# A change to a kernel

A Trainium2 kernel in raw Bass. Each change is traced through the code before it is run; then its result is given, and at the end why.

## The inputs

From the reference program:

~~~python
D_MODEL = 1024
BATCH = 1
SEQ = 256
DEPTH = 2
GRID_W = 64
ROPE_THETA = 10000.0
EPS = 1e-6
Q_BLOCK = 128
MLA_HEADS = 8
MLA_Q_LORA = 256
MLA_KV_LORA = 128
MLA_NOPE = 64
MLA_ROPE = 32
MLA_V = 64
MLA_QK = MLA_NOPE + MLA_ROPE
GQA_HEADS = 8
GQA_KV_HEADS = 2
GQA_HEAD_DIM = 64
POOL_WINDOWS = (2, 4, 8, 16)
POOL_GROUPS = 4
POOL_GROUP = 128
POOL_WIDTH = POOL_GROUPS * POOL_GROUP
N_BRANCH = 3
MLA_OUT = MLA_HEADS * MLA_V
GQA_OUT = GQA_HEADS * GQA_HEAD_DIM
D_FF = 2816
CONV_W = 3
IN_SIZES = (MLA_Q_LORA, MLA_KV_LORA, MLA_ROPE,
            GQA_HEADS * GQA_HEAD_DIM, GQA_KV_HEADS * GQA_HEAD_DIM, GQA_KV_HEADS * GQA_HEAD_DIM,
            POOL_WIDTH, N_BRANCH * D_MODEL)
IN_WIDTH = (MLA_Q_LORA + MLA_KV_LORA + MLA_ROPE
            + (GQA_HEADS + 2 * GQA_KV_HEADS) * GQA_HEAD_DIM
            + POOL_WIDTH + N_BRANCH * D_MODEL)
PLE_DIM = 256
HEAD_DIM = 64
DIFF_HEADS = 4
DSA_HEADS = 8
IDX_HEADS = 8
IDX_DIM = 64
TOPK_MAX = 256
N_GROUPS = 4
D_EXPERT = 256
def setup_inputs(seed=0):
    out = dict(first_inputs(seed))
    for name, value in second_inputs(seed + 1).items():
        if name != "x":
            out[name + "_2"] = value
    return out
def setup_inputs(seed=0):
    import zlib
    import numpy as np
    out = dict(_drawn_inputs(seed))
    spreads = {}
    factors = {'mla_q_norm_g': 2.944,
     'mla_q_head_g': 2.921,
     'mla_k_head_g': 2.713,
     'gqa_q_head_g': 3.018,
     'gqa_k_head_g': 2.96,
     'ffn_conv_b': 2.801,
     'diff_subln_g_2': 8.0,
     'ln1_g_2': 2.866,
     'ln1_b_2': 2.937,
     'b_route_group_2': 8.0,
     'b_route_expert_2': 8.0,
     'ln2_g_2': 3.539,
     'ln2_b_2': 3.038}
    for name, (base, spread) in spreads.items():
        noise = np.random.default_rng([zlib.crc32(name.encode()), seed]).standard_normal(out[name].shape)
        drawn = base * np.exp(spread * noise) if base else spread * noise
        out[name] = __import__('jax').numpy.asarray(drawn.astype(out[name].dtype))
    for name, factor in factors.items():
        out[name] = (out[name] * factor).astype(out[name].dtype)
    return out
~~~

## The kernel

This version passes the check below. Parts that the changes do not touch are left out, as marked.

~~~python
from contextlib import ExitStack
import numpy as np
import concourse.bass as bass
from concourse import mybir
F32 = mybir.dt.float32
F32R = mybir.dt.float32r
I32 = mybir.dt.int32
ACT = mybir.ActivationFunctionType
ALU = mybir.AluOpType
AX_X = mybir.AxisListType.X
P = 128
S = 256
T = S // P
D = 1024
KD = D // P
DEPTH = 2
# ... lines 17 to 34 left out
N_G, E_G, D_E = 4, 8, 256
N_E = N_G * E_G
ALPHA = (2 * DEPTH) ** 0.25
# ... lines 38 to 44 left out
CHUNK = 2048
FFN_TURN = (6, 2, (1, 1, 2, 2, 0, 0))
WINDOW_TURN = (24, 15, (4, 4, 1, 10, 0, 0))
# ... lines 48 to 59 left out
class Chain:
    def __init__(self, eng, done):
        self.eng, self.done, self.n, self.i, self.per = eng, done, 0, None, 0
    def __call__(self, ins):
        self.n += 1
        ins.then_inc(self.done, 1)
        self.eng.wait_ge(self.done, later(self.n, self.i, self.per))
# ... lines 67 to 72 left out
class Lots:
    def __init__(self, order, filled, drained):
        count = [0] * len(filled)
        self.filled_s, self.drained_s, self.use = filled, drained, {}
        for name, lot in order:
            self.use[name] = (lot, count[lot])
            count[lot] += 1
    def claim(self, pe, name, i=None, per=0):
        self.wait_before(pe, name, i, per)
        return self.use[name][0]
    def filled(self, name):
        return self.filled_s[self.use[name][0]]
    def drained(self, name):
        return self.drained_s[self.use[name][0]]
    def wait_filled(self, eng, name, i=None, per=0):
        lot, n = self.use[name]
        eng.wait_ge(self.filled_s[lot], later(n + 1, i, per))
        return lot
    def wait_before(self, eng, name, i=None, per=0):
        lot, n = self.use[name]
        if n:
            eng.wait_ge(self.drained_s[lot], later(n, i, per))
    def wait_drained(self, eng, name, i=None, per=0):
        lot, n = self.use[name]
        eng.wait_ge(self.drained_s[lot], later(n + 1, i, per))
class Stream:
    def __init__(self, K, L, names, widths, ends, loads, turn, free_after, wide_from=None, fourth=None,
                 by_pool=()):
        self.K, self.L, self.names, self.width, self.ends = K, L, names, widths, ends
        self.turn_chunks, self.turn_used, self.turn_lots = turn
        self.free_after, self.fourth = free_after, fourth
        self.at = {n: j for j, n in enumerate(names) if n}
        self.loads = loads
        self.landed, self.ready, self.used, self.before = {}, {}, {}, {}
        self.raw_slot, self.raw_free = {}, {}
        slot, last, ready, used = [0] * (RING + 1), [None] * RING, 0, 0
# ... lines 109 to 136 left out
    def wait_used(self, eng, name, i=None):
        if name in self.ends:
            lot = self.L.use[self.ends[name]][0]
            self.L.wait_filled(eng, self.ends[name], i, self.turn_lots[lot])
        else:
            eng.wait_ge(self.K.sig["chunk_used"], later(self.used[name], i, self.turn_used))
# ... lines 143 to 145 left out
    def split_hi(self, act, name, i=None):
        K, r, n = self.K, self.slot(name), self.columns(name)
        act.wait_ge(self.arrived(name), later(self.landed[name], i, 16 * self.turn_chunks // self.ring))
        for other in self.free_after.get(name, [self.before[name]] if self.before[name] else []):
            if other in self.at:
                self.wait_used(act, other, i)
            else:
                self.L.wait_filled(act, other, i, self.turn_lots[self.L.use[other][0]])
        act.activation(K.hi[:, r, 0:n], self.raw(name)[:, 0:n], ACT.Copy).then_inc(K.sig["hi_ready"], 1)
    def split_lo(self, dve, name, i=None):
        K, r, n = self.K, self.slot(name), self.columns(name)
# ... lines 157 to 159 left out
    def hi_to(self, act, name, n=0):
        while self.next_hi <= min(self.at[name] + n, len(self.names) - 1):
            if self.names[self.next_hi]:
                self.split_hi(act, self.names[self.next_hi])
            self.next_hi += 1
    def lo_to(self, dve, name, n=0):
        while self.next_lo <= min(self.at[name] + n, len(self.names) - 1):
            chunk = self.names[self.next_lo]
            if chunk and chunk not in self.by_pool:
                self.lo_in_order(dve, chunk, self.names[self.next_lo - 1] in self.by_pool)
            self.next_lo += 1
# ... lines 171 to 177 left out
    def parts(self, pe, name, i=None):
        K, r = self.K, self.slot(name)
        pe.wait_ge(K.sig["lo_ready"], later(self.ready[name], i, self.turn_chunks))
        return K.hi[:, r, :], K.lo[:, r, :]
    def done(self, last, name):
        if name not in self.ends:
            last.then_inc(self.K.sig["chunk_used"], 1)
def mm3(pe, out, a, b, start, stop):
    pe.matmul(out, a[0], b[0], start=start, stop=False)
    pe.matmul(out, a[0], b[1], start=False, stop=False)
    return pe.matmul(out, a[1], b[0], start=False, stop=stop)
# ... lines 189 to 191 left out
        self.sig = Signals(nc, ctx)
# ... lines 193 to 202 left out
        self.ps = [ctx.enter_context(nc.psum_tensor(f"lot{n}", [P, 2, 512], F32)) for n in range(4)]
        self.landed = [self.sig[f"landed{r}"] for r in range(RING + 1)]
        self.filled = [self.sig[f"filled{n}"] for n in range(6)]
        self.drained = [self.sig[f"drained{n}"] for n in range(6)]
# ... lines 207 to 211 left out
    def over(self, name, shape, offset, dtype=F32):
        return self.nc.alloc_sbuf_tensor_at(name, shape, dtype, offset=offset)
def token_product(K, ST, pe, out, xT, name, start, stop, k0, kn, n, tiles=range(T), c0=0, cn=None, i=None):
    w = [v[:, 0:kn * n].rearrange("p (k c) -> p k c", k=kn) for v in ST.parts(pe, name, i)]
    cn = n if cn is None else cn
    for t in tiles:
        for k in range(kn):
            last = mm3(pe, out(t), [v[:, k0 + k, t * P:(t + 1) * P] for v in xT],
                       [v[:, k, c0:c0 + cn] for v in w], start and k == 0, stop and k == kn - 1)
    return last
def project(K, L, ST, pe, name, chunks, n, xT, kn=4, turned=()):
    lot = L.claim(pe, name)
    for c, chunk in enumerate(chunks):
        for half in turned[c:c + 1] if len(chunks) > 1 else turned:
            L.wait_drained(pe, half)
        last = token_product(K, ST, pe, lambda t: K.ps[lot][:, t, 0:n], xT, chunk, c == 0, c == len(chunks) - 1,
                             c * kn, kn, n)
        ST.done(last, chunk)
    last.then_inc(L.filled(name), 1)
def transpose_x(K, L, pe, src, names, normed=None):
# ... lines 232 to 234 left out
        lot = L.claim(pe, name)
# ... lines 236 to 241 left out
def flat(ap):
    return ap.rearrange("p a b -> p (a b)")
def act_hi(K, L, act, name, dst, src=None):
    lot = L.wait_filled(act, name)
    act.activation(dst, flat(K.ps[lot][:, :, :]) if src is None else src(lot), ACT.Copy)\
       .then_inc(K.sig[f"hi_{name}"], 1)
def dve_lo(K, L, dve, name, dst, hi, src=None):
    lot = L.use[name][0]
    dve.wait_ge(K.sig[f"hi_{name}"], 1)
    dve.tensor_tensor(dst, flat(K.ps[lot][:, :, :]) if src is None else src(lot), hi.bitcast(F32),
                      ALU.subtract).then_inc(L.drained(name), 1)
class Attention:
    def __init__(self, K, L, tag, units, q, k, v, scale, p, pt, mask=None, out=None, norms=None):
        self.K, self.L, self.tag, self.units = K, L, tag, units
# ... lines 256 to 260 left out
    def lots(tag, units, then=None, begun=False, out=3):
        order = [] if begun else [(f"{tag}S0", 0), (f"{tag}S1", 1)]
# ... lines 263 to 271 left out
        lot = self.L.claim(pe, f"{self.tag}S{u}")
# ... lines 273 to 280 left out
        K, L, tag = self.K, self.L, self.tag
# ... lines 282 to 309 left out
        K = self.K
# ... lines 311 to 365 left out
        K, L, tag = self.K, self.L, self.tag
# ... lines 367 to 371 left out
        lot = L.use[f"{tag}S{u}"][0]
# ... lines 373 to 382 left out
        K, L, tag = self.K, self.L, self.tag
# ... lines 384 to 401 left out
    def maxima(self, dve, link, u, last_turned=None):
        K, L, tag = self.K, self.L, self.tag
        neg = K.stat[:, 208:216].rearrange("p (b n) -> p b n", b=2)
        top = K.stat[:, 216:220]
        lot = L.wait_filled(dve, f"{tag}S{u}")
# ... lines 407 to 431 left out
    def dve(self, dve, link, then=None, begun=False):
        K, L, tag = self.K, self.L, self.tag
# ... lines 434 to 463 left out
def ffn_lots(steps):
    order = [("H0", 0)]
# ... lines 466 to 498 left out
        lot = L.claim(pe, f"H{e}", i, 1)
        for bank, name in enumerate((f"G{e}", f"U{e}")):
# ... lines 501 to 523 left out
def ffn_act(K, L, ST, act, steps, first, second, wait_full, h_hi, tail):
    def high(e, i):
        wait_full(e, i)
        act.activation(h_hi[:, e % 2, :, :], K.h[:, :, :], ACT.Copy).then_inc(K.sig["h_hi"], 1)
# ... lines 528 to 587 left out
        last = dve.bn_stats(stats[:, t, c, :], K.x[:, t, c * 512:(c + 1) * 512])
    link(last)
def moments(K, dve, link):
    stats = K.stat[:, 176:200].rearrange("p (t c n) -> p t c n", t=T, c=2)
    both = K.stat[:, 226:230].rearrange("p (t n) -> p t n", t=T)
    for t in range(T):
        last = dve.bn_aggr(both[:, t, :], stats[:, t, :, :])
# ... lines 595 to 618 left out
def moments_of(K, dve, link, t):
    both = K.stat[:, 226:230].rearrange("p (t n) -> p t n", t=T)
    link(dve.bn_aggr(both[:, t, :], K.stat[:, 176:200].rearrange("p (t c n) -> p t c n", t=T, c=2)[:, t, :, :]))
    return both[:, t, 0:1], both[:, t, 1:2]
def stats_of(K, dve, t, c):
    stats = K.stat[:, 176:200].rearrange("p (t c n) -> p t c n", t=T, c=2)
    return dve.bn_stats(stats[:, t, c, :], K.x[:, t, c * 512:(c + 1) * 512])
# ... lines 626 to 637 left out
def transpose_tile(K, L, pe, src, name, t, normed):
    lot = L.claim(pe, name)
    dst = flat(K.ps[lot][:, :, :])
    for k in range(KD):
        if k % 4 == 0:
            pe.wait_ge(normed, 2 * t + k // 4 + 1)
        last = pe.transpose(dst[:, k * P:(k + 1) * P], src[:, t, k * P:(k + 1) * P], K.ident[:, :])
    last.then_inc(L.filled(name), 1)
def by_feature(K, lot):
    return flat(K.ps[lot][:, :, :]).rearrange("p (k s) -> p k s", k=KD)
# ... lines 648 to 667 left out
        K.base = K.floor
# ... lines 669 to 672 left out
        def over(name, shape, at, dtype=F32, off=0):
            return K.over("one_" + name, shape, o[at] + off, dtype)
        KB = 1024
        self.hT_hi = tile("hT_hi", [P, KD, S], F32R)
# ... lines 677 to 710 left out
def block_one(K, M, layer):
    nc, A, sig, st = K.nc, K.A, K.sig, K.stat
    names = ONE_CHUNKS + ffn_chunks(FF_STEPS)
    order = [("xT0", 0), ("xT1", 1), ("lat", 2), ("gkv", 3), ("gq", 0), ("cT", 1), ("q0", 2), ("q1", 3), ("kv0", 0),
# ... lines 715 to 723 left out
    L = Lots(order, K.filled, K.drained)
    ST = Stream(K, L, names, ONE_WIDTHS, ONE_ENDS | ffn_ends(FF_STEPS), {}, FFN_TURN, {},
                by_pool=())
    K.h = M.conv[:, 1, :, :]
    hT = (M.hT_hi, M.hT_lo)
# ... lines 729 to 777 left out
    with nc.Block() as block:
# ... lines 779 to 802 left out
        def _(pe):
# ... lines 804 to 820 left out
            for name, chunk, n, k0, kn in (("q", "uq", MLA_H * MLA_QK, 0, 2), ("kv", "ukv", MLA_H * 2 * HD, 2, 1)):
                for t in range(T):
                    lot = L.claim(pe, f"{name}{t}")
                    for bank in range(2):
                        c0, cn = bank * 512, min(512, n - bank * 512)
                        last = token_product(K, ST, pe, lambda t: K.ps[lot][:, bank, 0:cn], cT, chunk, True, True,
                                             k0, kn, n, tiles=(t,), c0=c0, cn=cn)
# ... lines 828 to 944 left out
            def branch_m(c, t):
                if t == 0:
                    L.claim(pe, f"bm{c}")
                token_product(K, ST, pe, lambda t: K.ps[c][:, t, :], (M.mT_hi, M.mT_lo), f"bm{c}", True, True, 0, 4, 512,
                              tiles=(t,)).then_inc(L.filled(f"bm{c}") if t else sig["bm_first"], 1)
# ... lines 950 to 958 left out
            def out_part(c, k, t):
                return token_product(K, ST, pe, lambda t: K.ps[(3, 0)[t]][:, c, :], hT, f"wo{c}{k}", k == 0, k == 1,
                                     4 * k, 4, 512, tiles=(t,))
# ... lines 962 to 974 left out
            L.wait_drained(pe, "mT1")
            out_part(0, 1, 0)
            out_part(1, 1, 0).then_inc(L.filled("wot0"), 1)
# ... lines 978 to 980 left out
            out_part(1, 1, 1).then_inc(L.filled("wot1"), 1)
# ... lines 982 to 986 left out
        def _(act):
# ... lines 988 to 994 left out
            def take(name, dst, part=None, rows=P):
                lot = L.wait_filled(act, name)
                src = flat(K.ps[lot][:, :, :])[0:rows, :] if part is None else part(K.ps[lot])
                act.activation(dst, src, ACT.Copy).then_inc(L.drained(name), 1)
# ... lines 999 to 1129 left out
        def _(dve):
            link = Chain(dve, sig["dve_chain"])
            def take(name, dst, part=None, rows=P):
                lot = L.wait_filled(dve, name)
                src = flat(K.ps[lot][:, :, :])[0:rows, :] if part is None else part(K.ps[lot])
                dve.tensor_copy(dst, src).then_inc(L.drained(name), 1)
# ... lines 1136 to 1238 left out
            def branch_tile(name, b, c, t):
                L.wait_filled(dve, f"{name}{c}t{t}")
                gate = M.gates[:, t, b * D + c * 512:b * D + (c + 1) * 512]
                out = merged[:, t, c * 512:(c + 1) * 512]
                if name == "bp":
                    mul(out, K.ps[3][:, 1, :], gate).then_inc(L.drained(f"{name}{c}t{t}"), 1)
                    return
                mul(gate, K.ps[3][:, 1, :], gate).then_inc(L.drained(f"{name}{c}t{t}"), 1)
# ... lines 1247 to 1297 left out
            def merge_m(c, t):
# ... lines 1299 to 1302 left out
                gate = M.gates[:, t, c * 512:(c + 1) * 512]
# ... lines 1304 to 1310 left out
                dve.tensor_tensor(out, out, gate, ALU.add).then_inc(sig["merged"], 1)
# ... lines 1312 to 1320 left out
            def add_out(t):
                lot = L.wait_filled(dve, f"wot{t}")
                dve.tensor_tensor(K.x[:, t, :], K.x[:, t, :], flat(K.ps[lot][:, :, :]), ALU.add)\
                   .then_inc(L.drained(f"wot{t}"), 1)
                L.wait_drained(dve, f"wot{t}")
                stats_of(K, dve, t, 0)
                link(stats_of(K, dve, t, 1))
            def add_halves(t):
                lot = L.use[f"wot{t}"][0]
                for c in range(2):
                    if c == 0:
                        ST.wait_used(dve, "wo01")
                    else:
                        L.wait_filled(dve, f"wot{t}")
# ... lines 1335 to 1338 left out
                    else:
                        ins.then_inc(L.drained(f"wot{t}"), 1)
                        L.wait_drained(dve, f"wot{t}")
# ... lines 1342 to 1372 left out
            def add(e, i, t):
                return dve.tensor_tensor(K.x[:, t, :], K.x[:, t, :],
                                         flat(K.ps[L.use[f"Y{e}t{t}"][0]][:, :, :]), ALU.add)
            def last_step():
                e = FF_STEPS - 1
                lot = L.use[f"H{e}"][0]
# ... lines 1379 to 1398 left out
        @block.gpsimd
        def _(pool):
# ... lines 1401 to 1407 stand in the diff
            "bd0": "bd0t1", "bd1": "bd1", "bs0": "bs0", "bs1": "bs1"}
TWO_ENDS |= {f"{n}1": n for n in ("iq", "dq", "dk", "sq", "sk", "dv", "sv")}
TWO_ENDS |= {f"g{g}b": f"g{g}t1" for g in range(4)}
TWO_COLUMNS = {"dq": C_DQ, "dk": C_DK, "dv": C_DV, "sq": C_SQ, "sk": C_SK, "sv": C_SV, "iq": C_IQ}
class TwoTiles:
    def __init__(self, K):
        K.base = K.floor
# ... lines 1415 to 1418 left out
        def over(name, shape, at, dtype=F32, off=0):
            return K.over("two_" + name, shape, o[at] + off, dtype)
# ... lines 1421 to 1423 left out
        self.hT_hi = tile("hT_hi", [P, KD, S], F32R)
        self.hT_lo = tile("hT_lo", [P, KD, S], F32R)
        self.x_before = over("x_before", [P, T, D], "hT_hi")
# ... lines 1427 to 1434 left out
        self.sT_hi = over("sT_hi", [P, 4, S], "dqT", F32R)
        self.sT_lo = over("sT_lo", [P, 4, S], "dkT", F32R)
# ... lines 1437 to 1442 stand in the diff
        self.pgate = over("pgate", [P, 2, T, 512], "dkT")
        self.tmp = tile("tmp", [P, T, D])
# ... lines 1445 to 1449 left out
        self.xg_hi = over("xg_hi", [P, KD, N_G * P], "gates", F32R)
        self.xg_lo = over("xg_lo", [P, KD, N_G * P], "p", F32R)
        self.slot_r = over("slot", [P, T, (N_G + 1) * P], "pr", F32R, 18 * KB)
        self.slot = self.slot_r[:, :, :].bitcast(F32)
        self.x_hi = over("x_hi", [P, T, D], "pr", F32R)
        self.x_lo = over("x_lo", [P, T, D], "tmp", F32R)
        self.slotT = over("slotT", [P, N_G * S], "pr", off=23 * KB)
# ... lines 1457 to 1461 left out
        self.act = over("act", [P, 2, D_E], "score")
# ... lines 1463 to 1473 left out
        self.xw_hi = over("xw_hi", [P, KD, P], "tmp", F32R, 4 * KB)
        self.xw_lo = tile("xw_lo", [P, KD, P], F32R)
        self.tri = tile("tri", [P, 2 * P])
        self.slots = tile("slots", [P, P])
        self.weight = tile("weight", [P, N_E])
        self.over_f = tile("over_f", [P, 8])
        self.over = tile("over", [P, 2], I32)
# ... lines 1481 to 1484 left out
    nc, A, sig, st = K.nc, K.A, K.sig, K.stat
# ... lines 1486 to 1524 left out
        K, L = self.K, self.L
# ... lines 1526 to 1532 left out
        K = self.K
# ... lines 1534 to 1568 left out
def window_lots(tag):
    order = []
# ... lines 1571 to 1577 left out
class Windows:
    def __init__(self, K, M, L, ST, source):
        self.K, self.M, self.L, self.ST, self.source = K, M, L, ST, source
# ... lines 1581 to 1586 left out
        ST = self.ST
# ... lines 1588 to 1592 left out
        K, M, ST = self.K, self.M, self.ST
# ... lines 1594 to 1602 left out
    def hidden_all(self, pe, tag, e, i):
        self.L.claim(pe, f"H{e}{tag}", i, 4)
        self.hidden(pe, tag, e, 0, i)
        self.hidden(pe, tag, e, 1, i)
    def pe(self, pe, tag, i):
        K, M, L, ST = self.K, self.M, self.L, self.ST
        for e in range(E_G):
            more = e + 1 < E_G or tag == "a"
            if more:
                if e + 1 == E_G:
                    pe.wait_ge(K.sig["xw_hi"], later(2, i, 1))
                    pe.wait_ge(K.sig["xw_lo"], later(2, i, 1))
# ... lines 1615 to 1639 left out
        lot = self.L.claim(pe, name, i, WINDOW_TURN[2][self.L.use[name][0]])
# ... lines 1641 to 1644 left out
    def act(self, act, tag, i):
        K, M, L, ST = self.K, self.M, self.L, self.ST
        for e in range(E_G):
# ... lines 1648 to 1652 left out
            act.activation(M.act[:, 0, :], K.ps[lot][:, 0, 0:D_E], ACT.Silu).then_inc(K.sig["silu"], 1)
            if tag == "a" and e + 1 == E_G:
                act.activation(M.xw_hi[:, :, :], M.xg_hi[:, :, bass.ds(i * P + P, P)].bitcast(F32), ACT.Copy)\
                   .then_inc(K.sig["xw_hi"], 1)
# ... lines 1657 to 1660 left out
            act.activation(flat(M.h_hi[:, :, :]), K.ps[3][:, 0, 0:D_E], ACT.Copy).then_inc(K.sig["h_hi"], 1)
        if tag == "a":
            ST.split_hi(act, "G1a", i + 1)
            ST.split_hi(act, "U1a", i + 1)
        L.wait_filled(act, f"Y{tag}", i, 1)
        act.activation(M.y[:, 0:512], K.ps[2][:, 0, :], ACT.Copy).then_inc(K.sig["y_half"], 1)
    def dve(self, dve, tag, i, first, n):
        K, M, L, ST = self.K, self.M, self.L, self.ST
        for e in range(E_G):
# ... lines 1670 to 1674 left out
            lot = L.use[self.lot_of(tag, e)][0]
            dve.scalar_tensor_tensor(M.act[:, 1, :], K.ps[lot][:, 1, 0:D_E], M.weight[:, bass.ds(first + e, 1)],
                                     M.act[:, 0, :], ALU.mult, ALU.mult).then_inc(K.drained[lot], 1)
# ... lines 1678 to 1684 stand in the diff
            ST.split_lo(dve, f"D{e}{tag}", i)
            dve.wait_ge(K.sig["h_hi"], later(n * E_G + e + 1, i, E_G))
            dve.tensor_tensor(flat(M.h_lo[:, :, :]), K.ps[3][:, 0, 0:D_E], flat(M.h_hi[:, :, :]).bitcast(F32),
                              ALU.subtract).then_inc(L.drained(f"T{e}{tag}"), 1)
        if tag == "a":
            ST.split_lo(dve, "G1a", i + 1)
            ST.split_lo(dve, "U1a", i + 1)
        dve.wait_ge(K.sig["y_half"], later(n + 1, i, 1))
        dve.tensor_copy(M.y[:, 512:D], K.ps[2][:, 1, :]).then_inc(L.drained(f"Y{tag}"), 1)
    def add(self, dve, name, t, i):
        lot = self.L.wait_filled(dve, name, i, WINDOW_TURN[2][self.L.use[name][0]])
# ... lines 1696 to 1721 left out
        last = dve.scalar_tensor_tensor(x, x, mean, g[:, h * 512:(h + 1) * 512], ALU.subtract, ALU.mult)
# ... lines 1723 to 1729 left out
def block_two(K, M, layer):
    nc, A, sig, st = K.nc, K.A, K.sig, K.stat
    names = TWO_CHUNKS + ["G0a", "U0a"] + window_chunks("a") + window_chunks("z") + \
        ["G0b", "U0b"] + window_chunks("b")
    order = [("xT0", 0), ("xT1", 1), ("iq", 2), ("ik", 3), ("dq", 0), ("dk", 1), ("sq", 2), ("iqT", 3), ("ikT", 0),
             ("sk", 1), ("I0", 2), ("I1", 3), ("I2", 2), ("I3", 3), ("dv", 0), ("dqT", 3), ("dkT", 2),
             ("sv", 1), ("skT", 3), ("sqT", 2)]
# ... lines 1737 to 1749 stand in the diff
    pair = lambda tile: lambda u, h: tile[h * HD:(h + 1) * HD, u, :]
    over_two = lambda m: m[:, :, :].unsqueeze(1).to_broadcast([P, 2, T, S])
    da = DiffAttention(K, L, "da", DIFF_H, q=pair(M.dqT), k=pair(M.dkT),
# ... lines 1753 to 1757 left out
    def source(name):
# ... lines 1759 to 1768 left out
        if name[:2] == "pg":
            return square(A["w_ple_gate_2"][layer], int(name[2]), int(name[3]))
        if name == "wple":
# ... lines 1772 to 1781 left out
    W = Windows(K, M, L, ST, expert_source)
    last_turn = N_G - 2
    with nc.Block() as block:
# ... lines 1785 to 1809 left out
                for at, tile, src, s in (("wo00", M.ln_g, "ln1_g_2", "n1_gain"), ("wo00", M.ln_b, "ln1_b_2", "n1_gain"),
                                         ("wo10", M.ln2_g, "ln2_g_2", "n2_gain"), ("wo10", M.ln2_b, "ln2_b_2", "n2_gain")):
# ... lines 1812 to 1822 left out
        def _(pe):
            def both(*names):
                for n in names:
                    L.wait_drained(pe, n)
# ... lines 1827 to 1874 left out
            def branch_first(t):
                L.claim(pe, f"bd0t{t}")
                token_product(K, ST, pe, lambda t: K.ps[3][:, 1, :], (M.yT_hi, M.yT_lo), "bd0", True, True, 0, 4, 512,
                              tiles=(t,)).then_inc(L.filled(f"bd0t{t}"), 1)
# ... lines 1879 to 1926 left out
            token_product(K, ST, pe, lambda t: K.ps[2][:, t, :], (M.yT_hi, M.yT_lo), "bd1", True, True, 0, 4, 512)\
                .then_inc(L.filled("bd1"), 1)
            def branch_s(c, t):
                lot = L.use[f"bs{c}"][0]
                if t == 0:
                    L.claim(pe, f"bs{c}")
                token_product(K, ST, pe, lambda t: K.ps[lot][:, t, :], (M.sT_hi, M.sT_lo), f"bs{c}", True, True, 0, 4, 512,
                              tiles=(t,)).then_inc(L.filled(f"bs{c}") if t else sig["bs_first"], 1)
# ... lines 1935 to 1943 left out
            def out_part(c, k, t):
                return token_product(K, ST, pe, lambda t: K.ps[(2, 1)[t]][:, c, :], hT, f"wo{c}{k}", k == 0, k == 1,
                                     4 * k, 4, 512, tiles=(t,))
            both("saO3")
# ... lines 1948 to 1950 left out
            both("bd0t1")
            turn_merged(0)
            branch_s(1, 1)
            L.claim(pe, "wot0")
            L.claim(pe, "wot1")
            both("mT0")
            out_part(0, 0, 0)
# ... lines 1958 to 1983 stand in the diff
            tri, ones = M.tri[:, 0:P], M.tri[:, P:2 * P]
            out = K.ps[lot]
            pe.matmul(out[:, 0, 0:N_G], tri, hot[:, 0, :], start=True, stop=True)
            pe.matmul(out[:, 0, N_G:2 * N_G], ones, hot[:, 0, :], start=True, stop=False)
# ... lines 1988 to 1999 stand in the diff
                lot = L.claim(pe, f"xg{j}")
                for kk in range(2):
                    k = 2 * j + kk
                    for t in range(T):
                        for x in (M.x_hi, M.x_lo):
                            last = pe.matmul(K.ps[lot][:, kk, :], x[:, t, k * P:(k + 1) * P],
# ... lines 2006 to 2011 stand in the diff
                    at = (w * T + t) * P
                    last = pe.transpose(flat(K.ps[lot][:, :, :])[:, at:at + P], M.slot[:, t, w * P:(w + 1) * P],
                                        K.ident[:, :])
            last.then_inc(L.filled("slotT"), 1)
            lot = L.claim(pe, "weight")
            for w in range(N_G):
                for t in range(T):
# ... lines 2019 to 2029 stand in the diff
            L.wait_drained(pe, "Yz", last_turn, 1)
            pe.wait_ge(sig["back"], N_G + 1)
            for t in range(T):
                W.give_back(pe, f"S{t}f", t, last_turn)
            with pe.If(W.overflow(pe) > 0):
                lot = L.claim(pe, "more", last_turn, 4)
                for k in range(KD):
                    for t in range(T):
                        last = pe.matmul(flat(K.ps[lot][:, :, :])[:, k * P:(k + 1) * P],
                                         M.x_before[:, t, :].rearrange("p (q k) -> p k q", k=KD)[:, k, :], M.slot[:, t, N_G * P:], start=t == 0,
# ... lines 2040 to 2050 left out
                W.hidden_all(pe, "b", 0, last_turn)
                W.pe(pe, "b", last_turn)
                L.wait_drained(pe, "Yb", last_turn, 1)
                for t in range(T):
                    W.give_back(pe, f"S{t}g", t, last_turn)
        @block.scalar
        def _(act):
            def take(name, dst, part=None, func=ACT.Copy):
                lot = L.wait_filled(act, name)
                src = flat(K.ps[lot][:, :, :]) if part is None else part(K.ps[lot])
                act.activation(dst, src, func).then_inc(L.drained(name), 1)
            def whole(ps):
# ... lines 2063 to 2134 left out
            act_hi(K, L, act, "yT", flat(M.yT_hi[:, :, :]))
# ... lines 2136 to 2142 left out
            ST.hi_to(act, "wo00")
            act_hi(K, L, act, "mT0", flat(M.hT_hi[:, 0:4, :]))
            ST.hi_to(act, "wo10")
# ... lines 2146 to 2179 stand in the diff
            W.act(act, "z", last_turn)
            with act.If(W.overflow(act) > 0):
                lot = L.wait_filled(act, "more", last_turn, 4)
                act.activation(flat(M.xw_hi[:, :, :]), flat(K.ps[lot][:, :, :]), ACT.Copy).then_inc(sig["more_hi"], 1)
                lot = L.wait_filled(act, "turned", last_turn, 10)
                act.activation(M.back[:, :], K.ps[lot][:, 0, 0:S], ACT.Copy).then_inc(sig["turned_hi"], 1)
                ST.split_hi(act, "G0b", last_turn)
                ST.split_hi(act, "U0b", last_turn)
                W.act(act, "b", last_turn)
            root_act(K, act, "n2")
        @block.vector
        def _(dve):
            link = Chain(dve, sig["dve_chain"])
            def tt(out, a, b, op):
                return dve.tensor_tensor(out, a, b, op)
            def take(name, dst, part=None):
                lot = L.wait_filled(dve, name)
                dve.tensor_copy(dst, flat(K.ps[lot][:, :, :]) if part is None else part(K.ps[lot]))\
                   .then_inc(L.drained(name), 1)
            cos, sin = M.rot[:, :, 0:8], M.rot[:, :, 8:16]
            dve_lo(K, L, dve, "xT0", flat(M.hT_lo[:, 0:4, :]), flat(M.hT_hi[:, 0:4, :]))
            dve_lo(K, L, dve, "xT1", flat(M.hT_lo[:, 4:8, :]), flat(M.hT_hi[:, 4:8, :]))
# ... lines 2202 to 2204 left out
            take("ik", M.pr[:, :, C_IK:C_GA], lambda ps: ps[:, :, 0:HD + IDX_H])
# ... lines 2206 to 2208 left out
            link(tt(prod, lam[:, :, 0, :], lam[:, :, 1, :], ALU.mult))
# ... lines 2210 to 2311 left out
            tt(ya, ya, over_heads(M.sub[:, :], DIFF_H, P), ALU.mult).then_inc(sig["ya_normed"], 1)
# ... lines 2313 to 2330 left out
            tt(merged[:, :, 512:D], K.ps[lot][:, :, :], M.gates[:, :, 512:D], ALU.mult).then_inc(L.drained("bd1"), 1)
            L.wait_drained(dve, "bd0t1")
            L.wait_drained(dve, "bd1")
            def merge_s(c, t):
                lot = L.use[f"bs{c}"][0]
# ... lines 2336 to 2339 left out
                gate = M.gates[:, t, D + c * 512:D + (c + 1) * 512]
                out = merged[:, t, c * 512:(c + 1) * 512]
                ins = tt(gate, K.ps[lot][:, t, :], gate, ALU.mult)
# ... lines 2343 to 2347 left out
                tt(out, out, gate, ALU.add).then_inc(sig["merged"], 1)
            merge_s(0, 0)
            merge_s(0, 1)
            ST.lo_to(dve, "wo00")
            merge_s(1, 0)
            dve_lo(K, L, dve, "mT0", flat(M.hT_lo[:, 0:4, :]), flat(M.hT_hi[:, 0:4, :]))
            merge_s(1, 1)
            ST.lo_to(dve, "wo10")
# ... lines 2356 to 2375 stand in the diff
            low_tile(1)
            ST.lo_to(dve, "pg01")
            lot = L.wait_filled(dve, "rt")
            tt(M.logit[:, :, :], K.ps[lot][:, :, 0:N_ROUTE],
               M.route_b[:, :].unsqueeze(1).to_broadcast([P, T, N_ROUTE]), ALU.add).then_inc(L.drained("rt"), 1)
            L.wait_drained(dve, "rt")
            def first_of(out, v, top, index, n, signal="dve_chain"):
                small = M.r[:, 7, :, 0:n]
                link(tt(small, v, top.to_broadcast([P, T, n]), ALU.is_equal))
# ... lines 2385 to 2387 left out
                last = tt(out, small, st[:, 146:148].unsqueeze(2).to_broadcast([P, T, n]), ALU.is_equal)
# ... lines 2389 to 2400 left out
            tt(M.r[:, 0, :, 0:N_G], g, top.to_broadcast([P, T, N_G]), ALU.subtract).then_inc(sig["group_shift"], 1)
# ... lines 2402 to 2404 left out
            link(tt(r32, e, hot.unsqueeze(3).to_broadcast([P, T, N_G, E_G]), ALU.mult))
# ... lines 2406 to 2408 left out
            tt(pe_, el, top.to_broadcast([P, T, E_G]), ALU.subtract).then_inc(sig["expert_shift"], 1)
# ... lines 2410 to 2413 left out
            link(tt(one, one, two, ALU.add))
# ... lines 2415 to 2417 left out
            link(tt(one, one, pe_, ALU.mult))
            link(dve.tensor_reduce(st[:, 150:152], one, AX_X, ALU.add))
            link(tt(st[:, 148:150], st[:, 148:150], st[:, 150:152], ALU.mult))
            link(dve.reciprocal(st[:, 148:150], st[:, 148:150]))
            link(tt(one, one, st[:, 148:150].unsqueeze(2).to_broadcast([P, T, E_G]), ALU.mult))
            ST.lo_to(dve, "pg10")
            lot = L.wait_filled(dve, "rank")
            link(tt(small4, K.ps[lot][:, 0, 0:T * N_G].rearrange("p (t g) -> p t g", t=T), hot, ALU.mult))
            dve.tensor_scalar(M.over_f[:, 0:N_G], K.ps[lot][:, 1, 0:N_G], float(P), None, ALU.is_gt)\
                .then_inc(L.drained("rank"), 1)
            L.wait_drained(dve, "rank")
            link(dve.tensor_reduce(st[:, 160:162], small4, AX_X, ALU.add))
            link(dve.tensor_scalar(st[:, 162:164], st[:, 160:162], float(P), None, ALU.subtract))
            for t in range(T):
                for w in range(N_G):
                    dve.tensor_scalar(M.slot_r[:, t, w * P:(w + 1) * P], M.slots[:, :], st[:, 160 + t:161 + t],
                                      hot[:, t, w:w + 1], ALU.is_equal, ALU.mult)
# ... lines 2435 to 2442 stand in the diff
                          M.x_hi[:, t, :].rearrange("p (k q) -> p k q", k=KD).bitcast(F32), ALU.subtract)
            last.then_inc(sig["x_lo"], 1)
# ... lines 2445 to 2464 stand in the diff
            W.dve(dve, "z", last_turn, (N_G - 1) * E_G, 1)
            for t in range(T):
                W.add(dve, f"S{t}f", t, last_turn)
            with dve.If(W.overflow(dve) > 0):
                dve.wait_ge(sig["more_hi"], 1)
                lot = L.use["more"][0]
                dve.tensor_tensor(flat(M.xw_lo[:, :, :]), flat(K.ps[lot][:, :, :]),
                                  flat(M.xw_hi[:, :, :]).bitcast(F32), ALU.subtract).then_inc(L.drained("more"), 1)
                dve.wait_ge(sig["turned_hi"], 1)
                lot = L.use["turned"][0]
                dve.tensor_copy(M.weight[:, 0:E_G], K.ps[lot][:, 1, 0:E_G]).then_inc(L.drained("turned"), 1)
# ... lines 2476 to 2478 left out
                W.dve(dve, "b", last_turn, 0, 2)
                for t in range(T):
                    W.add(dve, f"S{t}g", t, last_turn)
# ... lines 2482 to 2487 left out
            norm_dve(K, dve, link, "n2", M.ln2_g, M.ln2_b)
        @block.gpsimd
# ... lines 2490 to 2509 stand in the diff
                pool.tensor_copy(M.back[:, :], M.slotT[:, bass.ds(i * S, S)]).then_inc(sig["back"], 1)
            L.wait_filled(pool, "S1z", last_turn, 10)
            pool.tensor_copy(M.back[:, :], M.slotT[:, (N_G - 1) * S:]).then_inc(sig["back"], 1)
# ... lines 2513 to 2527 left out
def constants():
    rope = np.concatenate([*axial_tables(ROPE), *axial_tables(HD)], axis=-1)
    window = np.zeros((S, POOL_G, S), np.float32)
    for g, w in enumerate(POOL_WINDOWS):
# ... lines 2532 to 2548 left out
        K = Core(nc, ctx, A)
# ... lines 2550 to 2582 left out
~~~

## The check

Each version is built for the chip and then run in the instruction-level simulator with its race detector on. The run must end, and the outputs must be finite and agree with the reference within bounds. A version can fail by a data race, a semaphore race, a deadlock, NaN or inf, wrong values, a read of memory that it has not written, or a refusal by the build. The simulator fills memory that was never written with NaN and refuses most reads of bytes that still belong to an earlier tile.

## Change 1, to the kernel above

~~~diff
--- before.py
+++ after.py
@@ -1401,7 +1401,7 @@
             ST.lo_by_pool(pool)
 TWO_CHUNKS = ["iq0", "iq1", "ik", "dq0", "dq1", "dk0", "dk1", "sq0", "sq1", "sk0", "sk1", "dv0", "dv1", "sv0", "sv1",
               "g0a", "g0b", "g1a", "g1b", "g2a", "g2b", "g3a", "g3b", "bd0", "bd1", "bs0", "bs1",
-              "wo00", "wo10", "wo01", "wo11", "route", "pg00", "pg01", "pg10", "pg11", "wple"]
+              "wo00", "wo10", "wo01", "wo11", "wple", "route", "pg00", "pg01", "pg10", "pg11"]
 N_ROUTE = N_G + N_E
 TWO_WIDTHS = {"ik": KD * (HD + IDX_H), "route": KD * N_ROUTE}
 TWO_ENDS = {"ik": "ik", "wo11": "wot1", "route": "rt", "pg01": "pg0", "pg11": "pg1", "wple": "pl1",
@@ -1437,6 +1437,7 @@
         self.yT_hi = tile("yT_hi", [P, 4, S], F32R)
         self.yT_lo = tile("yT_lo", [P, 4, S], F32R)
         self.fourth = over("fourth", [P, CHUNK], "skT")
+        self.pl = over("pl", [P, 2, T, 512], "yT_hi")
         self.ikT = tile("ikT", [P, S])
         self.pT_hi = over("pT_hi", [P, 2, S], "dqT", F32R)
         self.pT_lo = over("pT_lo", [P, 2, S], "dqT", F32R, 2 * KB)
@@ -1678,7 +1679,6 @@
             if tag == "a" and e + 1 == E_G:
                 dve.tensor_copy(M.xw_lo[:, :, :], M.xg_lo[:, :, bass.ds(i * P + P, P)]).then_inc(K.sig["xw_lo"], 1)
             if tag != "b" and 2 <= e <= T + 1:
-                dve.wait_ge(K.sig["pool_chain"], 4)
                 self.add(dve, f"S{e - 2}{tag}", e - 2, i)
             if more:
                 ST.split_lo(dve, f"U{e + 1}{tag}", i)
@@ -1737,13 +1737,13 @@
     order += Attention.lots("da", DIFF_H, then="sa", out=4) + Attention.lots("sa", DSA_H // 2, begun=True, out=4)
     order += [(f"g{g}t{t}", 5) for g in range(4) for t in range(T)] + [("bd0t0", 5), ("bd0t1", 5)]
     order += [("yT", 0), ("bs0", 1), ("bs1", 0), ("bd1", 2), ("mT0", 3), ("wot0", 2), ("wot1", 1), ("mT1", 0),
-              ("pT", 3), ("nTt0", 0), ("nTt1", 3), ("rt", 1), ("pg0", 0), ("rank", 2), ("pg1", 1), ("pl0", 3), ("pl1", 2)]
-    order += [("xg0", 0), ("xg1", 1), ("xg2", 2), ("xg3", 3), ("slotT", 3), ("weight", 0), ("H0a", 0)]
+              ("pT", 3), ("nTt0", 0), ("pl0", 3), ("pl1", 2), ("nTt1", 0), ("rt", 1), ("pg0", 3), ("rank", 0), ("pg1", 2)]
+    order += [("xg0", 0), ("xg1", 1), ("xg2", 3), ("xg3", 2), ("H0a", 0), ("slotT", 3), ("weight", 2)]
     order += window_lots("a") + window_lots("z") + [("S0f", 3), ("S1f", 2), ("more", 1), ("turned", 3), ("H0b", 0)]
     order += window_lots("b") + [("S0g", 3), ("S1g", 2)]
     L = Lots(order, K.filled, K.drained)
     ST = Stream(K, L, names, TWO_WIDTHS, TWO_ENDS | window_ends("a") | window_ends("z") | window_ends("b"),
-                {"route": 2}, WINDOW_TURN, {"G1a": ["G0a"], "U1a": ["H0a"], "D0a": ["H0a", "xg2"]}, "G0a", M.fourth,
+                {"route": 2}, WINDOW_TURN, {"G1a": ["G0a"], "U1a": ["H0a"], "D0a": ["H0a", "weight"]}, "G0a", M.fourth,
                 by_pool=())
     hT = (M.hT_hi, M.hT_lo)
     merged = M.tmp
@@ -1958,26 +1958,43 @@
             ST.done(out_part(0, 0, 1), "wo00")
             turn_merged(1)
             out_part(1, 0, 0)
-            ST.done(out_part(1, 0, 1), "wo10")
-            both("mT1")
             pe.wait_ge(sig["ple_rows"], 16)
             turn("pT", M.ple[:, :, :], 2)
+            both("mT1")
             out_part(0, 1, 0)
             out_part(1, 1, 0).then_inc(L.filled("wot0"), 1)
+            ST.done(out_part(1, 0, 1), "wo10")
             ST.done(out_part(0, 1, 1), "wo01")
+            transpose_tile(K, L, pe, K.x, "nTt0", 0, sig["n1_normed"])
             out_part(1, 1, 1).then_inc(L.filled("wot1"), 1)
-            for t in range(T):
-                transpose_tile(K, L, pe, K.x, f"nTt{t}", t, sig["n1_normed"])
-            lot = L.claim(pe, "rt")
-            w = ST.parts(pe, "route")
-            for t in range(T):
+            both("pT")
+            for c in range(2):
+                lot = L.claim(pe, f"pl{c}")
+                token_product(K, ST, pe, lambda t: K.ps[lot][:, t, :], (M.pT_hi, M.pT_lo), "wple", True, True,
+                              0, 2, D, c0=c * 512, cn=512).then_inc(L.filled(f"pl{c}"), 1)
+            def route_tile(t):
+                lot = L.use["rt"][0]
+                if t == 0:
+                    L.claim(pe, "rt")
+                w = ST.parts(pe, "route")
                 both(f"nTt{t}")
                 for k in range(KD):
                     c = slice(k * N_ROUTE, (k + 2) * N_ROUTE)
                     last = mm3(pe, K.ps[lot][:, t, 0:2 * N_ROUTE], [v[:, k, t * P:(t + 1) * P] for v in hT],
                                [v[:, c] for v in w], k == 0, k == KD - 1)
-            last.then_inc(L.filled("rt"), 1)
-            project(K, L, ST, pe, "pg0", ("pg00", "pg01"), 512, hT)
+                if t:
+                    last.then_inc(L.filled("rt"), 1)
+            def gate_part(c, k, t):
+                lot = L.use[f"pg{c}"][0]
+                return token_product(K, ST, pe, lambda t: K.ps[lot][:, t, :], hT, f"pg{c}{k}", k == 0, k == 1,
+                                     4 * k, 4, 512, tiles=(t,))
+            route_tile(0)
+            transpose_tile(K, L, pe, K.x, "nTt1", 1, sig["n1_normed"])
+            L.claim(pe, "pg0")
+            gate_part(0, 0, 0)
+            route_tile(1)
+            gate_part(0, 1, 0)
+            ST.done(gate_part(0, 0, 1), "pg00")
             pe.wait_ge(sig["group_hot"], 1)
             lot = L.claim(pe, "rank")
             hot = M.r[:, 1, :, 0:N_G]
@@ -1988,12 +2005,8 @@
             pe.matmul(out[:, 0, N_G:2 * N_G], tri, hot[:, 1, :], start=False, stop=True)
             pe.matmul(out[:, 1, 0:N_G], ones, hot[:, 0, :], start=True, stop=False)
             pe.matmul(out[:, 1, 0:N_G], ones, hot[:, 1, :], start=False, stop=True).then_inc(L.filled("rank"), 1)
+            gate_part(0, 1, 1).then_inc(L.filled("pg0"), 1)
             project(K, L, ST, pe, "pg1", ("pg10", "pg11"), 512, hT)
-            both("pT")
-            for c in range(2):
-                lot = L.claim(pe, f"pl{c}")
-                token_product(K, ST, pe, lambda t: K.ps[lot][:, t, :], (M.pT_hi, M.pT_lo), "wple", True, True,
-                              0, 2, D, c0=c * 512, cn=512).then_inc(L.filled(f"pl{c}"), 1)
             pe.wait_ge(sig["slots"], 1)
             pe.wait_ge(sig["x_lo"], 1)
             for j in range(KD // 2):
@@ -2006,6 +2019,15 @@
                                              M.slot_r[:, t, 0:N_G * P], start=t == 0 and x is M.x_hi,
                                              stop=t == T - 1 and x is M.x_lo)
                 last.then_inc(L.filled(f"xg{j}"), 1)
+            lot = L.claim(pe, "H0a")
+            for bank, name in enumerate(("G0a", "U0a")):
+                w = [v[:, 0:CHUNK].rearrange("p (k c) -> p k c", k=KD) for v in ST.parts(pe, name)]
+                for k in range(KD):
+                    both(f"xg{k // 2}")
+                    last = mm3(pe, K.ps[lot][:, bank, 0:D_E], [v[:, k, 0:P] for v in (M.xg_hi, M.xg_lo)],
+                               [v[:, k, :] for v in w], k == 0, k == KD - 1)
+                ST.done(last, name)
+            last.then_inc(L.filled("H0a"), 1)
             lot = L.claim(pe, "slotT")
             for w in range(N_G):
                 for t in range(T):
@@ -2019,11 +2041,9 @@
                     last = pe.matmul(K.ps[lot][:, 0, w * E_G:(w + 1) * E_G], M.slot[:, t, w * P:(w + 1) * P],
                                      M.r[:, 4, t, :], start=t == 0, stop=t == T - 1)
             last.then_inc(L.filled("weight"), 1)
-            both("xg0", "xg1", "xg2", "xg3")
             pe.wait_ge(sig["y_start"], 1)
             pe.wait_ge(sig["xw_hi"], 1)
             pe.wait_ge(sig["xw_lo"], 1)
-            W.hidden_all(pe, "a", 0, None)
             with pe.Fori(0, N_G - 1) as i:
                 W.pe(pe, "a", i)
             W.pe(pe, "z", last_turn)
@@ -2146,34 +2166,36 @@
             act_hi(K, L, act, "mT1", flat(M.hT_hi[:, 4:8, :]))
             ST.hi_to(act, "wo11")
             act_hi(K, L, act, "pT", flat(M.pT_hi[:, :, :]), lambda lot: K.ps[lot][:, 0, :])
-            ST.hi_to(act, "route")
             act.activation(st[:, 232:233], K.ident[:, 0:1], ACT.Sqrt)
             root_act_of(K, act, "n1", 0)
+            ST.hi_to(act, "wple")
+            act_hi(K, L, act, "nTt0", M.hT_hi[:, :, 0:P], lambda lot: by_feature(K, lot))
             ST.hi_to(act, "pg00")
-            act_hi(K, L, act, "nTt0", M.hT_hi[:, :, 0:P], lambda lot: by_feature(K, lot))
             root_act_of(K, act, "n1", 1)
+            def permuted(t):
+                act.wait_ge(sig["n1_normed"], 2 * T)
+                act.activation(M.x_hi[:, t, :].rearrange("p (k q) -> p k q", k=KD),
+                               K.x[:, t, :].rearrange("p (q k) -> p k q", k=KD), ACT.Copy).then_inc(sig["x_hi"], 1)
+            take("pl0", M.pl[:, 0, :, :], whole)
+            take("pl1", M.pl[:, 1, :, :], whole)
+            ST.hi_to(act, "pg01")
             act_hi(K, L, act, "nTt1", M.hT_hi[:, :, P:S], lambda lot: by_feature(K, lot))
-            ST.hi_to(act, "pg01")
-            act.wait_ge(sig["n1_normed"], 4)
-            for t in range(T):
-                last = act.activation(M.x_hi[:, t, :].rearrange("p (k q) -> p k q", k=KD),
-                                      K.x[:, t, :].rearrange("p (q k) -> p k q", k=KD), ACT.Copy)
-            last.then_inc(sig["x_hi"], 1)
+            permuted(0)
+            permuted(1)
+            ST.hi_to(act, "pg10")
             act.wait_ge(sig["group_shift"], 1)
             act.activation(M.r[:, 0, :, 0:N_G], M.r[:, 0, :, 0:N_G], ACT.Exp).then_inc(sig["group_exps"], 1)
             act.wait_ge(sig["expert_shift"], 1)
             act.activation(M.r[:, 3, :, :], M.r[:, 3, :, :], ACT.Exp).then_inc(sig["expert_exps"], 1)
-            ST.hi_to(act, "pg01", 2)
+            ST.hi_to(act, "pg11")
             take("pg0", M.pgate[:, 0, :, :], whole, ACT.Sigmoid)
-            ST.hi_to(act, "pg11", 1)
+            ST.hi_to(act, "U0a")
             take("pg1", M.pgate[:, 1, :, :], whole, ACT.Sigmoid)
-            ST.hi_to(act, "G0a")
             for j in range(KD // 2):
-                if j == 2:
-                    ST.hi_to(act, "U0a")
                 act_hi(K, L, act, f"xg{j}", flat(M.xg_hi[:, 2 * j:2 * j + 2, :]))
+            act.activation(M.xw_hi[:, :, :], M.xg_hi[:, :, 0:P].bitcast(F32), ACT.Copy).then_inc(sig["xw_hi"], 1)
+            ST.hi_to(act, "G1a")
             take("slotT", M.slotT[:, :])
-            act.activation(M.xw_hi[:, :, :], M.xg_hi[:, :, 0:P].bitcast(F32), ACT.Copy).then_inc(sig["xw_hi"], 1)
             ST.hi_to(act, "U1a")
             with act.Fori(0, N_G - 1) as i:
                 W.act(act, "a", i)
@@ -2356,20 +2378,28 @@
             dve_lo(K, L, dve, "mT1", flat(M.hT_lo[:, 4:8, :]), flat(M.hT_hi[:, 4:8, :]))
             ST.lo_to(dve, "wo11")
             dve_lo(K, L, dve, "pT", flat(M.pT_lo[:, :, :]), flat(M.pT_hi[:, :, :]), lambda lot: K.ps[lot][:, 0, :])
-            ST.lo_to(dve, "route")
-            def add_out(t):
-                lot = L.wait_filled(dve, f"wot{t}")
-                dve.scalar_tensor_tensor(K.x[:, t, :], K.x[:, t, :], ALPHA, flat(K.ps[lot][:, :, :]), ALU.mult, ALU.add)\
-                   .then_inc(L.drained(f"wot{t}"), 1)
-                L.wait_drained(dve, f"wot{t}")
-                stats_of(K, dve, t, 0)
-                link(stats_of(K, dve, t, 1))
             def low_tile(t):
                 dve_lo(K, L, dve, f"nTt{t}", M.hT_lo[:, :, t * P:(t + 1) * P], M.hT_hi[:, :, t * P:(t + 1) * P],
                        lambda lot: by_feature(K, lot))
-            add_out(0)
+            def add_half(t, c, lot):
+                x = K.x[:, t, c * 512:(c + 1) * 512]
+                return dve.scalar_tensor_tensor(x, x, ALPHA, K.ps[lot][:, c, :], ALU.mult, ALU.add)
+            lot = L.wait_filled(dve, "wot0")
+            dve.scalar_tensor_tensor(K.x[:, 0, :], K.x[:, 0, :], ALPHA, flat(K.ps[lot][:, :, :]), ALU.mult, ALU.add)\
+               .then_inc(L.drained("wot0"), 1)
+            L.wait_drained(dve, "wot0")
+            stats_of(K, dve, 0, 0)
+            link(stats_of(K, dve, 0, 1))
             norm_dve_of(K, dve, link, "n1", 0, M.ln_g, M.ln_b)
-            add_out(1)
+            lot = L.use["wot1"][0]
+            ST.wait_used(dve, "wo01")
+            link(add_half(1, 0, lot))
+            stats_of(K, dve, 1, 0)
+            ST.lo_to(dve, "route")
+            L.wait_filled(dve, "wot1")
+            add_half(1, 1, lot).then_inc(L.drained("wot1"), 1)
+            L.wait_drained(dve, "wot1")
+            link(stats_of(K, dve, 1, 1))
             low_tile(0)
             norm_dve_of(K, dve, link, "n1", 1, M.ln_g, M.ln_b)
             ST.lo_to(dve, "pg00")
@@ -2435,8 +2465,8 @@
                 last = dve.tensor_scalar(M.slot_r[:, t, N_G * P:], M.slots[:, :], st[:, 162 + t:163 + t], None,
                                          ALU.is_equal)
             last.then_inc(sig["slots"], 1)
-            ST.lo_to(dve, "pg11", 1)
-            dve.wait_ge(sig["x_hi"], 1)
+            ST.lo_to(dve, "pg11")
+            dve.wait_ge(sig["x_hi"], 2)
             for t in range(T):
                 last = tt(M.x_lo[:, t, :].rearrange("p (k q) -> p k q", k=KD),
                           K.x[:, t, :].rearrange("p (q k) -> p k q", k=KD),
@@ -2445,20 +2475,24 @@
             link(tt(M.over_f[:, 4:8], M.over_f[:, 0:N_G], M.iota[:, 0:N_G], ALU.mult))
             link(dve.tensor_reduce(st[:, 164:166], M.over_f[:, :].rearrange("p (a g) -> p a g", a=2), AX_X, ALU.add))
             dve.tensor_copy(M.over[:, :], st[:, 164:166]).then_inc(sig["overflow"], 1)
+            ST.lo_to(dve, "U0a")
+            def gated(c):
+                L.wait_drained(dve, f"pl{c}")
+                L.wait_drained(dve, f"pg{c}")
+                link(tt(M.pgate[:, c, :, :], M.pgate[:, c, :, :], M.pl[:, c, :, :], ALU.mult))
+            for j in range(KD // 2):
+                dve_lo(K, L, dve, f"xg{j}", flat(M.xg_lo[:, 2 * j:2 * j + 2, :]), flat(M.xg_hi[:, 2 * j:2 * j + 2, :]))
+            dve.tensor_copy(M.xw_lo[:, :, :], M.xg_lo[:, :, 0:P]).then_inc(sig["xw_lo"], 1)
+            gated(0)
+            gated(1)
+            dve.wait_ge(sig["x_kept"], 1)
             for c in range(2):
-                lot = L.wait_filled(dve, f"pl{c}")
-                L.wait_drained(dve, f"pg{c}")
-                gate = M.pgate[:, c, :, :]
-                tt(gate, gate, K.ps[lot][:, :, :], ALU.mult).then_inc(L.drained(f"pl{c}"), 1)
-            ST.lo_to(dve, "G0a")
-            for j in range(KD // 2):
-                if j == 2:
-                    ST.lo_to(dve, "U0a")
-                dve_lo(K, L, dve, f"xg{j}", flat(M.xg_lo[:, 2 * j:2 * j + 2, :]), flat(M.xg_hi[:, 2 * j:2 * j + 2, :]))
+                x = K.x[:, :, c * 512:(c + 1) * 512]
+                last = dve.scalar_tensor_tensor(x, x, ALPHA, M.pgate[:, c, :, :], ALU.mult, ALU.add)
+            link(last)
             lot = L.wait_filled(dve, "weight")
             dve.tensor_copy(M.weight[:, :], K.ps[lot][:, 0, 0:N_E]).then_inc(L.drained("weight"), 1)
             L.wait_drained(dve, "weight")
-            dve.tensor_copy(M.xw_lo[:, :, :], M.xg_lo[:, :, 0:P]).then_inc(sig["xw_lo"], 1)
             ST.lo_to(dve, "U1a")
             with dve.Fori(0, N_G - 1) as i:
                 W.dve(dve, "a", i, i * E_G, 0)
@@ -2490,20 +2524,11 @@
         def _(pool):
             ST.lo_by_pool(pool)
             L.wait_filled(pool, "pg1")
-            pool.tensor_copy(M.x_before[:, :, :], K.x[:, :, :]).then_inc(sig["pool_chain"], 1)
-            pool.wait_ge(sig["pool_chain"], 1)
+            pool.tensor_copy(M.x_before[:, :, :], K.x[:, :, :]).then_inc(sig["x_kept"], 1)
             for j in range(KD // 2):
                 L.wait_filled(pool, f"xg{j}")
             pool.memset(M.y[:, :], 0.0).then_inc(sig["y_start"], 1)
             pool.memset(M.back[:, :], 0.0).then_inc(sig["back"], 1)
-            for c in range(2):
-                L.wait_drained(pool, f"pl{c}")
-            pool.tensor_scalar(K.x[:, :, :], K.x[:, :, :], ALPHA, None, ALU.mult).then_inc(sig["pool_chain"], 1)
-            pool.wait_ge(sig["pool_chain"], 2)
-            for c in range(2):
-                x = K.x[:, :, c * 512:(c + 1) * 512]
-                pool.tensor_tensor(x, x, M.pgate[:, c, :, :], ALU.add).then_inc(sig["pool_chain"], 1)
-            pool.wait_ge(sig["pool_chain"], 4)
             L.wait_drained(pool, "slotT")
             with pool.Fori(0, N_G - 1) as i:
                 L.wait_filled(pool, "S1a", i, 10)
~~~

### Trace

1. Hunks in order.
- `TWO_CHUNKS`: "wple" moves ahead of "route". The count stays 37.
- `TwoTiles`: new `M.pl`, [P,2,T,512], over "yT_hi".
- `Windows.dve`: `pool_chain` wait removed.
- Lots: `nTt1`,`pg0`,`rank`,`pg1`,`xg2`,`xg3`,`weight` are reassigned. `D0a` now frees after "weight".
- PE: `pT` is turned earlier, `nTt0` goes before the last out part, `pl` goes before the route, `pg0` is split by tile, and H0a is written out.
- ACT: `pl` is copied to SBUF, `x_hi` counts to 2, and `xw_hi` is written before `slotT` is taken.
- DVE: `wot1` is added in halves, the ALPHA add comes from Pool, and `xw_lo` is written earlier.
- Pool: only the copy to `x_before` stays, signalling `x_kept`.

2. Lot order per PSUM lot, with its claims in PE order.
- Lot 0: mT1, nTt0, nTt1, rank, xg0, H0a.
- Lot 1: wot1, rt, xg1.
- Lot 2: wot0, pl1, pg1, xg3, weight.
- Lot 3: mT0, pT, pl0, pg0, xg2, slotT.

PE claims each lot in this sequence. Each claim waits for one more drain than the previous claim. Every name has exactly one drain: `take` for pl, pg and slotT; `dve_lo` for mT, nTt, pT and xg; DVE for rt, rank, wot, weight and H0a. The counts agree.

3. Does PE hang before `wot1`? `out_part(1,1,0)` needs wo11 while wo10 and wo01 are live, so three chunks are held. The window chunk pattern (24 per turn, G/U/D) fits three high slots, and wo11 then reuses wo00's slot, marked used earlier. `nTt0` waits on `n1_normed` up to 2. DVE raises it after wot0, whose increment precedes the transpose. ACT does `root_act_of(...,0)` before `hi_to("wple")`. Nothing there needs wot1. No cycle appears.

4. Does ACT or DVE hang next? `hi_to("wple")` needs wo10, marked done before the nTt0 transpose. After nTt0, `hi_to("pg00")` splits route (needs wo01) and pg00 (needs wo11, hence wot1 filled), and PE issues both with no new ACT result. DVE's `lo_to("route")` waits for that split, with norm 0 already complete. DVE then adds the second half of wot1, does `low_tile(0)` and norm 1. ACT's pg01 needs pl1 filled, and PE gets there from wple and drained pT. The order closes.

5. Gates: pg10 needs rt filled, and `route_tile(1)` needs drained nTt1, which ACT handles before pg10. pg11 needs pg00 used, marked before PE waits on `group_hot`. `rank` is followed by `gate_part(0,1,1)`, so `take("pg0")` is met. G0a then needs pg0 and U0a needs pg10 used, and project pg1 marks pg10 without asking for U0a. The `done` order wo00, wo10, wo01, pg00, pg10, G0a matches the chunk order, so cumulative `chunk_used` thresholds hold.

6. PSUM halves: `add_half(1,0,lot)` reads bank 0 of lot 1 after `ST.wait_used(dve, "wo01")`. PE's remaining write `out_part(1,1,1)` goes to bank 1. The banks differ, so no collision of the kind the Trainium skill's PSUM page describes. For pg0, each tile owns a bank: bank 0 gets pg00 then pg01, and bank 1 does likewise. No group's start flag clears another open group.

7. H0a inline: operands are `xg_hi/xg_lo[:, k, 0:P]`, the same bytes that were copied into xw. `both(f"xg{k // 2}")` waits for DVE's drain, which follows ACT's high half. Then `ST.done(last, "G0a")` counts, while U0a ends with H0a as before. ACT's G1a split follows xg3 and needs G0a used. DVE produces all xg lows without G1a. H0a remains the last lot 0 use before the window. "weight" is the last lot 2 use, so with a step of 1 per turn, D0a waits for the previous turn's Y.

8. Is `xw_hi` written over live `x_lo`? It sits at tmp + 4 KB, inside `x_lo`'s 8 KB. ACT writes it after `act_hi` of xg3, whose fill follows every matmul that reads `x_lo`. `xw_lo` is its own tile. `x_hi` rises once per tile, and DVE waits for 2 before `x_lo`.

9. K.x after Pool's removal: `dve.wait_ge(K.sig["x_kept"], 1)` precedes the ALPHA add. ACT's permuting reads are covered by `x_hi` = 2, and PE's transposes by drained nTt1. `link(last)` precedes window adds on the same engine, so the removed `pool_chain` wait guarded writes that no longer exist. Pool's `x_before` over hT_hi waits for pg1 filled, the last read of hT.

10. `M.pl`: 2·2·512·4 = 8192 bytes, and yT_hi and yT_lo are 4096 each and declared together. Writers: `take("pl0")` and `take("pl1")`. PE's reads of yT in bd0 and bd1 come before pl's fills in PE order, and the Trainium skill's TensorE page states that matmuls complete in program order. `gated` waits on drained pl and drained pg before reading. The ACT copy from PSUM writes fp32 to SBUF, which is legal.

11. Can another overlay share those bytes while pl lives? `fourth` is 8 KB over skT and `pgate` is 8 KB over dkT, while a [P,4,S] tile is 4 KB. Each therefore runs 4 KB past its base tile. If skT stood directly before yT_hi, raw chunks from G0a onward could overwrite `pl[:,0]` before `gated(0)`. The lines that place these tiles (1427 to 1434) and the loader's waits are left out, so the printed lines do not establish an overlap.

12. PT moves: `pT_hi/lo` lie in dqT, where sT_hi lives. The pT transpose follows `branch_s(1,1)` on PE, so its fill covers those reads. `pgate` writes now follow pl's use of pT.

13. Weighing: the lots, chunk order, K.x chain and xw copies all close on printed lines. The riskiest new access is ACT's write of `M.pl`. Its old readers and its consumer are closed by `L.filled(f"pl{c}")` and `L.wait_drained(dve, f"pl{c}")`. A collision with `fourth` or `pgate` remains possible only through unseen placement. The forecast is that the version passes.

Verdict before the run: it passes the check (chance of passing: 66 in 100).

### Result

The version failed with a data race.

~~~text
RaceCondition: Single-core race (core 0)
READ(two_xg_hi_124) without proper synchronization with prior op WRITE(two_xg_hi_124) which is Activation instruction #593, but this READ is only synchronized with Activation instructions through #592.
Prior Instruction I-7876 : ACT Activation wait:S[filled0]>=15 out=[dt.float32r@two_xg_hi_124_set:[[4096, 128], [1, 1024]]] in=[dt.float32@lot0_set:[[1024, 128], [1, 1024]], 0, 1, 0] func=ActivationFunctionType.Copy  update:S[hi_xg0]++1
Current Instruction I-7883 : ACT Activation out=[dt.float32r@two_xw_hi_147_set:[[1024, 128], [1, 1024]]] in=[dt.float32@two_xg_hi_124_set:[[4096, 128], [512, 8], [1, 128]], 0, 1, 0] func=ActivationFunctionType.Copy  update:S[xw_hi]++1
~~~

## Trying a fix

The message names ACT #593, which writes `xg_hi` for `xg0` and increments `hi_xg0`; the later ACT copy into `xw_hi` reads that tile with ACT synchronized only through #592. The change moved the copy ahead of `take("slotT")`. That fill had supplied the order: PE claims `slotT` after xg drains, and those follow `dve_lo`'s waits on the high halves. The waits on xg fills cover PE's products, not ACT's own writes. A repair must wait for all four `hi_xg` signals before the copy; this keeps its early place. DVE has the same slip: `xw_lo` now reads `xg_lo` directly after four `dve_lo` writes, formerly separated by the `weight` drain. Waiting for the four xg drains cures it.

~~~diff
--- before.py
+++ after.py
@@ -2194,4 +2194,6 @@
             for j in range(KD // 2):
                 act_hi(K, L, act, f"xg{j}", flat(M.xg_hi[:, 2 * j:2 * j + 2, :]))
+            for j in range(KD // 2):
+                act.wait_ge(sig[f"hi_xg{j}"], 1)
             act.activation(M.xw_hi[:, :, :], M.xg_hi[:, :, 0:P].bitcast(F32), ACT.Copy).then_inc(sig["xw_hi"], 1)
             ST.hi_to(act, "G1a")
@@ -2483,4 +2485,6 @@
             for j in range(KD // 2):
                 dve_lo(K, L, dve, f"xg{j}", flat(M.xg_lo[:, 2 * j:2 * j + 2, :]), flat(M.xg_hi[:, 2 * j:2 * j + 2, :]))
+            for j in range(KD // 2):
+                L.wait_drained(dve, f"xg{j}")
             dve.tensor_copy(M.xw_lo[:, :, :], M.xg_lo[:, :, 0:P]).then_inc(sig["xw_lo"], 1)
             gated(0)
~~~

Each added wait names increments from instructions already issued on its own engine, so neither can deadlock. All four pieces of both sources are then complete. The next `slotT` drain follows PE's claim after the `xg2` drain, so it does not make the new threshold ambiguous. No count or space total changes. The remaining risk is a hidden second fault, chiefly the left-out placement of `M.pl` and `fourth`; passing is more likely than not. Chance of passing: 80 in 100.

The patched version passed the check.

With the two added wait loops the reported race is gone and the check finds no further fault; the patched version was not run on a chip. The ACT loop is the one that bears on the reported read. The patch cures the fault. The `xw_lo` loop was not tested alone, so its need is not proven. The try's "must" is too strong: moving the ACT copy back below `take("slotT", M.slotT[:, :])` would also restore the order, but would give up its early place. Both copies keep their early places, but ACT now waits for its own writes before `ST.hi_to(act, "G1a")`; that split could come ahead of the wait and the copy.

## Why change 1 failed

The deciding rule comes from the message: off PE, issue order on one engine does not make its earlier write complete. Before the change, the wait for the `slotT` fill, inside `take`, protected the ACT copy, and the `weight` waits protected the DVE copy.

Chip harm is unclear. The Trainium skill's VectorE page says that AWS's compiler treats a same-engine read-after-write as needing a semaphore. Its measured tensor case is stale only in the last ≈32 bf16 columns on VectorE, and these copies read columns 0 to 127 of each 512, away from the last write's tail.

The trace in hindsight. Step 8 went wrong. It asked "Is `xw_hi` written over live `x_lo`?" and settled only the destination. It never asked who writes the source `xg_hi`, or whether those writes are complete. Step 9 did treat DVE order with care through `link(last)`, but no step examined ACT's four writes followed directly by a read of what they wrote.

The diff showed that the copy now stood above `take("slotT", ...)`. `Chain`, which waits on its own engine's semaphore after every instruction handed to it, shows that this code does not trust same-engine order. Step 1 noted that `xw_lo` is written earlier, yet step 8 closed it with "its own tile", leaving its read of `xg_lo` unchecked. Step 13 repeated the error: it said that the "xw copies all close on printed lines" and named ACT's write of `M.pl` as the riskiest access.

Step 1 is also wrong that on Pool only the copy to `x_before` stays: the memsets of `M.y` and `M.back` and the loop that copies into `M.back` stay too. Step 3 also claims a fit in "three high slots", a number no printed line gives. Step 11's open suspicion about `fourth` and `M.pl` is not what the message reports, and the patched version passed with that placement unchanged.

To carry over. When a copy is moved above a wait, follow its source as well as its destination: if the same engine wrote the source, find the completion semaphore that still stands between the write and the read.
